# A change to a kernel

A Trainium2 kernel in Tile for eight cores. Each change is traced through the code before it is run; then its result is given, and at the end why.

## The inputs

From the reference program:

~~~python
D_MODEL = 1024
BATCH = 1
SEQ = 1024
DEPTH = 1
GDN_HEADS = 8
GDN_DK = 128
GDN_DV = 128
CONV_K = 4
CHUNK = 64
DSA_HEADS = 8
DSA_DH = 128
KV_RANK = 256
IDX_HEADS = 8
IDX_DIM = 64
TOPK_MAX = 256
Q_BLOCK = 128
NUM_BUCKETS = 32
MAX_DISTANCE = 128
EPS = 1e-6
GDN_W = GDN_HEADS * GDN_DV
DSA_W = DSA_HEADS * DSA_DH
SPLITS = (GDN_HEADS * GDN_DK, GDN_HEADS * GDN_DK, GDN_W,
          GDN_W, GDN_HEADS, GDN_HEADS,
          DSA_W, KV_RANK, DSA_W,
          IDX_HEADS * IDX_DIM, IDX_DIM, IDX_HEADS,
          2 * D_MODEL)
PROJ_W = sum(SPLITS)
kernel_name = 'hybrid_gdn_dsa_gated_merge_block'
_drawn_inputs = setup_float32
def setup_float32(seed: int = 0) -> dict:
    key = jax.random.key(0)
    ks = jax.random.split(key, 20)
    nrm = jax.random.normal
    D = D_MODEL
    x = nrm(ks[0], (BATCH, SEQ, D), jnp.float32)
    c = nrm(ks[1], (BATCH, D), jnp.float32)
    norm_g = 1.0 + 0.02 * nrm(ks[2], (DEPTH, D), jnp.float32)
    w_ada = nrm(ks[3], (DEPTH, D, 3 * D), jnp.float32) * D ** -0.5
    b_ada = 0.01 * nrm(ks[4], (DEPTH, 3 * D), jnp.float32)
    w_in = nrm(ks[5], (DEPTH, D, PROJ_W), jnp.float32) * D ** -0.5
    conv_w = nrm(ks[6], (DEPTH, CONV_K, 2 * GDN_HEADS * GDN_DK + GDN_W), jnp.float32) * CONV_K ** -0.5
    a_log = jnp.log(jax.random.uniform(ks[7], (DEPTH, GDN_HEADS), jnp.float32, 1.0, 16.0))
    dt = jnp.exp(jax.random.uniform(ks[8], (DEPTH, GDN_HEADS), jnp.float32,
                                    math.log(1e-3), math.log(1e-1)))
    dt_bias = jnp.log(jnp.expm1(dt))
    gdn_norm_g = 1.0 + 0.02 * nrm(ks[9], (DEPTH, GDN_DV), jnp.float32)
    w_o_gdn = nrm(ks[10], (DEPTH, GDN_W, D), jnp.float32) * GDN_W ** -0.5
    kv_norm_g = 1.0 + 0.02 * nrm(ks[11], (DEPTH, KV_RANK), jnp.float32)
    w_uk = nrm(ks[12], (DEPTH, KV_RANK, DSA_HEADS, DSA_DH), jnp.float32) * KV_RANK ** -0.5
    w_uv = nrm(ks[13], (DEPTH, KV_RANK, DSA_HEADS, DSA_DH), jnp.float32) * KV_RANK ** -0.5
    w_o_dsa = nrm(ks[14], (DEPTH, DSA_W, D), jnp.float32) * DSA_W ** -0.5
    w_out = nrm(ks[15], (DEPTH, D, D), jnp.float32) * D ** -0.5
    rel_bias = 0.5 * nrm(ks[16], (NUM_BUCKETS, DSA_HEADS), jnp.float32)
    final_g = 1.0 + 0.02 * nrm(ks[17], (D,), jnp.float32)
    return {'x': x, 'c': c, 'norm_g': norm_g, 'w_ada': w_ada, 'b_ada': b_ada, 'w_in': w_in,
            'conv_w': conv_w, 'a_log': a_log, 'dt_bias': dt_bias, 'gdn_norm_g': gdn_norm_g,
            'w_o_gdn': w_o_gdn, 'kv_norm_g': kv_norm_g, 'w_uk': w_uk, 'w_uv': w_uv,
            'w_o_dsa': w_o_dsa, 'w_out': w_out, 'rel_bias': rel_bias, 'final_g': final_g}
def setup_float32(seed=0):
    import zlib
    import numpy as np
    out = dict(_drawn_inputs(seed))
    spreads = {}
    factors = {'norm_g': 5.61,
     'b_ada': 6.559,
     'gdn_norm_g': 28.98,
     'kv_norm_g': 8.0,
     'rel_bias': 3.61,
     'final_g': 7.96}
    for name, (base, spread) in spreads.items():
        noise = np.random.default_rng([zlib.crc32(name.encode()), seed]).standard_normal(out[name].shape)
        drawn = base * np.exp(spread * noise) if base else spread * noise
        out[name] = __import__('jax').numpy.asarray(drawn.astype(out[name].dtype))
    for name, factor in factors.items():
        out[name] = (out[name] * factor).astype(out[name].dtype)
    return out
def setup_inputs():
    return {k: jnp.asarray(v).astype(jnp.bfloat16) for k, v in setup_float32(0).items()}
~~~

## The kernel

This version passes the check below. Parts that the changes do not touch are left out, as marked.

~~~python
import math
import numpy as np
import concourse.bass as bass
from concourse import mybir
from concourse.libnrt import PhysicalAddress, get_dma_mask_from_physical, logical_to_physical_core_id
dt = mybir.dt
F32, BF, HF = dt.float32, dt.bfloat16, dt.float16
ALU = mybir.AluOpType
ACTF = mybir.ActivationFunctionType
AX = mybir.AxisListType
GROUPS = [list(range(8))]
NEG = -1.0e30
EPS = 1e-6
N_BISECT = 12
NP = 4
QMAX = 16384.0
def input_shard_spec():
    eight = ("core_a", "core_b", "hbm")
    return {
        "w_ada": (None, None, eight),
        "b_ada": (None, eight),
        "a_log": (None, eight),
        "dt_bias": (None, eight),
    }
def _bucket(n):
    n = max(n, 0)
    if n < 16:
        return n
    v = 16 + int(np.float32(np.log(np.float32(n) / np.float32(16.0))) / np.float32(math.log(8.0)) * np.float32(16))
    return min(v, 31)
def _consts():
    i = np.arange(128)
    ident = np.eye(128, dtype=np.float32)
# ... lines 34 to 36 left out
    for s in (1, 2, 4, 8, 16, 32, 64):
        j, k = i[:, None], i[None, :]
        m = ((j // (2 * s) == k // (2 * s)) & ((j // s) % 2 == 0) & ((k // s) % 2 == 1)).astype(np.float32)
        lv.append(m)
    lv = np.concatenate(lv, 1).astype(np.float16)
    oh = np.zeros((8, 32, 376), np.float32)
    for c in range(8):
        for u in range(376):
            n = 128 + 8 * 15 + c - u
            if n >= 0:
                oh[c, _bucket(n), u] = 1.0
    tpos = (8 * i[:, None] + np.arange(8)[None, :]).astype(np.float32)
    sel = np.zeros((8, 16, 2), np.float16)
    for c in range(8):
        sel[c, c, 0] = 1
        sel[c, 8 + c, 1] = 1
    e48 = (np.arange(80)[:, None] % 16 == np.arange(16)[None, :]).astype(np.float16)
    oh4 = np.zeros((8, 4, 32, 376), np.float16)
    for g in range(4):
        oh4[:, g, :, 8 * g:] = oh[:, :, :376 - 8 * g]
    return c32, lv, oh4.reshape(8, 128, 376), tpos, sel, e48
def kernel(tc, ins, outs):
# ... lines 59 to 71 left out
    with es:
        const = es.enter_context(tc.sbuf_pool(name="const", bufs=1))
        wp = es.enter_context(tc.sbuf_pool(name="wp", bufs=1))
        act = es.enter_context(tc.sbuf_pool(name="act", bufs=1))
        ar = es.enter_context(tc.sbuf_pool(name="ar", bufs=1))
        wk = es.enter_context(tc.sbuf_pool(name="wk", bufs=2))
        ps = es.enter_context(tc.psum_pool(name="ps", bufs=3))
        psw = es.enter_context(tc.psum_pool(name="psw", bufs=2))
        QO, UO, CO = 30720, 38912, 45088
        def mm(tag="d"):
            return ps.tile([128, 512], F32, name="mm" + tag, tag=tag)
        def mmh(tag="d"):
            return ps.tile([128, 1024], HF, name="mmh" + tag, tag=tag)
        def half():
            return psw.tile([128, 512], F32, name="w", tag="w")
# ... lines 87 to 89 left out
        wrm = const.tile([128, 1], F32, name="wrm")
        nc.vector.memset(wrm[:], 0.0)
        nc.scalar.activation(wrm[:], wrm[:], ACTF.Silu)
        vec = const.tile([8, 128], BF, name="vec")
        dma(out=vec[:], in_=ins["c"].rearrange("o (k p) -> (o k) p", p=128))
        c32 = const.tile([128, 256], F32, name="c32")
# ... lines 96 to 98 left out
        wada = wp.tile([128, 8, 384], BF, name="wada", offset=0)
        wav = ins["w_ada"][0].rearrange("(k p) n -> p k n", p=128)
        dma(out=wada[:, 0:4], in_=wav[:, 0:4])
        xo = act.tile([128, 1024], BF, name="xo")
        dma(out=xo[:], in_=x.rearrange("(l r) d -> l r d", r=8)[:, bass.ds(pid, 1), :].rearrange("l r d -> l (r d)"))
        dma(out=wada[:, 4:8], in_=wav[:, 4:8])
        vec1 = const.tile([14, 128], BF, name="vec1")
# ... lines 106 to 114 left out
        wkv = wp.tile([128, 8, 272], BF, name="wkv", offset=6144)
        dma(out=wkv[:, :, 0:256], in_=wink[:, :, 5136:5392])
        wg = wp.tile([128, 8, 8, 128], BF, name="wg", offset=20992)
        wgv = w_in[:, 0:4096].rearrange("(k p) (g h n) -> p k g h n", p=128, g=4, h=8)
        dma(out=wg[:, :, 1], in_=wgv[:, :, 1, bass.ds(pid, 1), :].rearrange("p k h n -> p k (h n)"))
        wki = wp.tile([128, 8, 2, 64], BF, name="wki", offset=10752)
        gate0.append(dma(out=wki[:, :, 0], in_=wink[:, :, 6928:6992]))
        gate0.append(dma(out=wkv[:, :, 256:272], in_=wink[:, :, 4096:4112]))
        alog = const.tile([128, 2], BF, name="alog")
        adma(out=alog[:, 0:1], in_=ins["a_log"][:, :].broadcast_to([128, 1]))
        adma(out=alog[:, 1:2], in_=ins["dt_bias"][:, :].broadcast_to([128, 1]))
        tpos = const.tile([128, 1], F32, name="tpos")
        dma(out=tpos[:], in_=tpos_d[:, bass.ds(pid, 1)])
        sel = const.tile([16, 2], HF, name="sel")
        dma(out=sel[:], in_=sel_d[bass.ds(pid, 1), :, :].rearrange("o p n -> (o p) n"))
        vec2 = const.tile([12, 128], BF, name="vec2")
# ... lines 131 to 134 left out
        rb = const.tile([128, 2, 8], BF, name="rb")
# ... lines 136 to 138 left out
        oh = const.tile([128, 376], HF, name="oh")
        gate0.append(dma(out=oh[:], in_=oh_d[bass.ds(pid, 1), :, :].rearrange("o p n -> (o p) n")))
        gateh.append(dma(out=wg[:, :, 0], in_=wgv[:, :, 0, bass.ds(pid, 1), :].rearrange("p k h n -> p k (h n)")))
        wqi = wp.tile([128, 8, 512], BF, name="wqi", offset=12800)
        gate3.append(dma(out=wqi[:], in_=wink[:, :, 6416:6928]))
        wwi = wp.tile([128, 8, 8], BF, name="wwi")
        gate3.append(dma(out=wwi[:], in_=wink[:, :, 6992:7000]))
        for g in (2,):
            (gate0 if g == 0 else gate3).append(dma(out=wg[:, :, g], in_=wgv[:, :, g, bass.ds(pid, 1), :].rearrange("p k h n -> p k (h n)")))
        e48 = const.tile([80, 16], HF, name="e48")
        gate3.append(dma(out=e48[:], in_=e48_d[:, :]))
        lv = const.tile([128, 7, 128], HF, name="lv")
# ... lines 151 to 153 left out
        wuk = wp.tile([128, 2, 128], BF, name="wuk", offset=57856)
# ... lines 155 to 160 left out
        wuv = wp.tile([128, 2, 8, 128], BF, name="wuv", offset=53760)
        late.append(dma(out=wuv[:], in_=ins["w_uv"][0].rearrange("(t p) h d -> p t h d", p=128)))
        gate4 = []
        def wsq(n, o):
            v = ins[n][0].rearrange("(k p) n -> p k n", p=128)
            t = wp.tile([128, 8, 1024], BF, name=n, offset=o)
            for j in range(4):
                late.append(dma(out=t[:, 2 * j:2 * j + 2], in_=v[:, 2 * j:2 * j + 2]))
            return t
        wod = wsq("w_o_dsa", 0)
        wog = wsq("w_o_gdn", 37376)
        fg = const.tile([128, 1024], BF, name="fg")
# ... lines 173 to 176 left out
        def gate(dmas, on):
            for d in dmas:
                tc.add_manual_dep(d.ins, on.ins.name, mybir.DependencyInfo(mybir.DependencyClass.Sync, mybir.DependencyReason.DATA), reason="hold for the exchange")
        mhalf = const.tile([128, 16], F32, name="mhalf")
        nc.gpsimd.memset(mhalf[:], -0.5)
        identh = const.tile([128, 128], HF, name="identh")
        nc.vector.tensor_copy(identh[:], ident)
        identb = const.tile([128, 128], BF, name="identb")
        nc.vector.tensor_copy(identb[:], ident)
        negm = const.tile([128, 128], BF, name="negm")
        nc.vector.tensor_scalar(negm[:], tri, -1.0, -NEG, ALU.add, ALU.mult)
        ones32 = const.tile([128, 128], F32, name="ones32")
        nc.gpsimd.memset(ones32[:], 1.0)
        ones1 = const.tile([128, 1], BF, name="ones1")
        nc.gpsimd.memset(ones1[:], 1.0)
        io8 = const.tile([128, 8], F32, name="io8")
        nc.gpsimd.iota(io8[:], pattern=[[1, 8]], base=0, channel_multiplier=0, allow_small_or_imprecise_dtypes=True)
        esel = const.tile([128, 8, 8, 16], BF, name="esel")
        nc.gpsimd.tensor_copy(esel[:], identb[:].rearrange("p (b q) -> p b q", q=16).unsqueeze(2).broadcast_to([128, 8, 8, 16]))
        cols = const.tile([128, 34], F32, name="cols")
        pv = mmh()
        nc.tensor.transpose(pv[:, 0:8].bitcast(BF), vec[:], identb[0:8, 0:8])
        nc.vector.tensor_copy(cols[:, 0:8], pv[:, 0:8].bitcast(BF))
        sc = const.tile([128, 8], HF, name="sc")
        nc.scalar.activation(sc[:], cols[:, 0:8], ACTF.Silu)
        pv1 = mmh()
        nc.tensor.transpose(pv1[:, 0:14].bitcast(BF), vec1[:], identb[0:14, 0:14])
        nc.vector.tensor_copy(cols[:, 8:22], pv1[:, 0:14].bitcast(BF))
        def gather(dst, src, pat="R p f -> S p R f", rearr=False, stream=None, ns=None):
            with tc.collective(replica_groups=GROUPS, shared_outs=[dst], sems=1, stream=stream) as cc:
                (r,) = cc.sems
                kw = {"rearrange": pat} if rearr else {"repeat": pat}
                inc = cc.remote_dma_broadcast_einops(dst, src, remote_sem=r, **kw)
                cc.wait_inc(r, inc, acquire=[dst], expected_ns=ns)
        def rstd(out, ss, n, scale, eps):
            t = wk.tile([128, n], F32, name="rst%d" % n, tag="rst")
            nc.vector.tensor_scalar(t[:], ss, scale, eps, ALU.mult, ALU.add)
            nc.gpsimd.tensor_tensor(out, t[:], mhalf[:, 0:n], ALU.pow)
        junk = ar.tile([128, 1024], BF, name="junk", offset=QO)
        ssx = act.tile([128, 2], F32, name="ssx")
        nc.scalar.activation(junk[:, 0:512], xo[:, 0:512], ACTF.Square, accum_out=ssx[:, 0:1])
        nc.vector.scalar_tensor_tensor(junk[:, 512:1024], xo[:, 512:1024], 1.0, xo[:, 512:1024], ALU.mult, ALU.mult, accum_out=ssx[:, 1:2])
        nc.vector.tensor_add(ssx[:, 0:1], ssx[:, 0:1], ssx[:, 1:2])
        rx = act.tile([128, 1], F32, name="rx")
        rstd(rx[:], ssx[:, 0:1], 1, 1.0 / 1024, EPS)
        xr = wk.tile([128, 1024], HF, name="xr", tag="f4", bufs=2)
        for kk in range(2):
            nc.vector.tensor_scalar(xr[:, 512 * kk:512 * kk + 512], xo[:, 512 * kk:512 * kk + 512], rx[:], None, ALU.mult)
        xT = ar.tile([128, 1024], HF, name="xT", offset=QO + 2048)
        px = mmh("g")
# ... lines 227 to 231 left out
        hTa = ar.tile([128, 8, 1024], HF, name="hTa", offset=0)
# ... lines 233 to 237 left out
        mod_own = const.tile([128, 3], F32, name="mod_own")
        mo = nc.vector.tensor_add(mod_own[:], pm[:, 0:3], cols[:, 16:19])
        gate(gate0, mo)
        mod = const.tile([128, 8, 3], F32, name="mod")
        gather(mod[:], mod_own[:], ns=1200)
        modf = mod[:].rearrange("p r j -> p (r j)")
        gg = const.tile([128, 8], F32, name="gg")
        nc.vector.scalar_tensor_tensor(gg[:], modf[:, 8:16], 1.0, cols[:, 8:16], ALU.add, ALU.mult)
        alf = act.tile([128, 2], F32, name="alf")
        nc.gpsimd.tensor_copy(alf[:], alog[:])
        ea = act.tile([128, 1], F32, name="ea")
        nc.scalar.activation(ea[:], alf[:, 0:1], ACTF.Exp)
        nc.scalar.activation(wrm[:], ea[:], ACTF.Silu)
        hT = act.tile([128, 8, 128], HF, name="hT")
        for kt in range(8):
            o = px[:, 128 * kt:128 * kt + 128]
            if kt % 2 == 0:
                nc.vector.tensor_scalar(hT[:, kt], o, gg[:, kt:kt + 1], modf[:, kt:kt + 1], ALU.mult, ALU.add)
            else:
                lh = nc.scalar.activation(hT[:, kt], o, ACTF.Identity, bias=modf[:, kt:kt + 1], scale=gg[:, kt:kt + 1])
        gate(gate1, lh)
        gsm = const.tile([128, 8], HF, name="gsm")
        nc.gpsimd.tensor_scalar(gsm[:], modf[:, 16:24], 0.25, 0.0, ALU.mult, ALU.add)
        gd = nc.dram_tensor("gate_row", (1024,), HF)
        dma(out=gd.rearrange("(k p) -> p k", p=128), in_=gsm[:])
        gr = act.tile([128, 1024], HF, name="gr")
        late.append(dma(out=gr[:], in_=gd.rearrange("(o n) -> o n", o=1).broadcast_to([128, 1024])))
        nc.gpsimd.tensor_copy(wki[:, :, 1], wki[:, :, 0])
        kvo = act.tile([128, 512], HF, name="kvo")
        nc.gpsimd.memset(kvo[:, 384:512], 0.0)
        pc = mm()
        for k in range(8):
# ... lines 270 to 277 left out
        ssc = act.tile([128, 1], F32, name="ssc")
        nc.scalar.activation(junk[:, 0:256], pc[:, 0:256], ACTF.Square, accum_out=ssc[:])
        rc = act.tile([128, 1], F32, name="rc")
        rstd(rc[:], ssc[:], 1, 1.0 / 256, EPS)
        ckn = act.tile([128, 256], F32, name="ckn")
        nc.vector.tensor_scalar(ckn[:], pc[:, 0:256], rc[:], None, ALU.mult)
        pct = mm()
        for t in range(2):
            lkv = nc.tensor.transpose(pct[:, 128 * t:128 * t + 128], ckn[:, 128 * t:128 * t + 128], ident)
        for t in range(2):
            last = nc.vector.tensor_scalar(kvo[:, 128 * t:128 * t + 128], pct[:, 128 * t:128 * t + 128], cols[:, 19 + t:20 + t], None, ALU.mult)
        gate(gate3, last)
        kva = ar.tile([128, 8, 512], HF, name="kva", offset=16384)
        gather(kva[:], kvo[:], stream="kv", ns=4500)
        kvn = kva[:].rearrange("p r (s b q) -> p s b r q", s=4, b=8)
        ckN = act.tile([128, 2, 8, 128], HF, name="ckN")
        for t in range(2):
            nc.gpsimd.tensor_copy(ckN[:, t].rearrange("p b (r q) -> p b r q", r=8), kvn[:, t])
        kiN = act.tile([128, 8, 128], HF, name="kiN")
        nc.scalar.copy(kiN[:].rearrange("p b (r q) -> p b r q", r=8), kvn[:, 2])
        abN = act.tile([16, 8, 128], HF, name="abN")
        gate(gate2, nc.vector.tensor_copy(abN[:].rearrange("p b (q r) -> p b q r", r=8), kva[0:16, :, 384:512].rearrange("p r (b q) -> p b q r", b=8)))
        for kt in (0, 3):
            v = hTa[:, :, 128 * kt:128 * kt + 128]
            nc.scalar.activation(v, v, ACTF.Identity, bias=modf[:, kt:kt + 1], scale=gg[:, kt:kt + 1])
        v = hTa[:, :, 640:768]
        lhp = nc.gpsimd.tensor_scalar(v, v, gg[:, 5:6], modf[:, 5:6], ALU.mult, ALU.add)
        with tc.issue_after(last.ins):
            for kt in (1, 2, 4, 6, 7):
                v = hTa[:, :, 128 * kt:128 * kt + 128]
                lhv = nc.vector.tensor_scalar(v, v, gg[:, kt:kt + 1], modf[:, kt:kt + 1], ALU.mult, ALU.add)
        pv2 = mmh()
        nc.tensor.transpose(pv2[:, 0:12].bitcast(BF), vec2[:], identb[0:12, 0:12])
        nc.vector.tensor_copy(cols[:, 22:34], pv2[:, 0:12].bitcast(BF))
        dg = ar.tile([128, 12, 128], HF, name="dg", offset=CO + 4224)
        with tc.issue_after(lhp.ins):
          for i in range(12):
            nc.gpsimd.tensor_scalar(dg[:, i], identh[:], cols[:, 22 + i:23 + i], 0.0, ALU.mult, ALU.add)
        up = ar.tile([128, 3, 1028], HF, name="up", offset=UO)
        nc.gpsimd.memset(up[:, :, 0:4], 0.0)
        qkv = ar.tile([128, 4, 1024], HF, name="qkv", offset=QO)
        lastm = [None]
        def proj(g, hf, tag="d"):
            p = mm(tag)
            for i, k in enumerate((1, 2, 0, 5, 4, 6, 7, 3)):
                m = nc.tensor.matmul(p[:].rearrange("p (r n) -> p r n", r=4), wg[:, k, g], hTa[:, 4 * hf:4 * hf + 4, 128 * k:128 * k + 128], start=(i == 0), stop=(i == 7))
            lastm[0] = m
            return p
        with tc.issue_after(lkv.ins):
            for g in (1, 0):
                upv = up[:, g, 4:1028].rearrange("p (b q r) -> p r b q", b=8, r=8)
                for hf in range(2):
                    p = proj(g, hf, "g")
                    if hf == 0:
                        nc.vector.tensor_copy(upv[:, 0:4], p[:].rearrange("p (r b q) -> p r b q", r=4, b=8))
                    else:
                        nc.scalar.copy(upv[:, 4:8], p[:].rearrange("p (r b q) -> p r b q", r=4, b=8))
        lastq = lastm[0]
        with tc.issue_after(lastq.ins):
            qiT = act.tile([128, 4, 128], HF, name="qiT")
            pq = mm()
            for m in range(4):
                for k in range(8):
                    nc.tensor.matmul(pq[:, 128 * m:128 * m + 128], wqi[:, k, 128 * m:128 * m + 128], hT[:, k], start=(k == 0), stop=(k == 7))
            nc.scalar.activation(qiT[:].rearrange("p a b -> p (a b)"), pq[:], ACTF.Copy, scale=0.125)
            pwi = mm()
            for k in range(8):
                nc.tensor.matmul(pwi[:, 0:8], hT[:, k], wwi[:, k], start=(k == 0), stop=(k == 7))
            wis = act.tile([128, 8], F32, name="wis")
            nc.vector.tensor_copy(wis[:], pwi[:, 0:8])
            wab = act.tile([128, 8], F32, name="wab")
            nc.vector.tensor_scalar(wab[:], wis[:], -1.0, None, ALU.mult)
            nc.vector.tensor_max(wab[:], wab[:], wis[:])
            wsg = act.tile([128, 8], F32, name="wsg")
            nc.vector.tensor_scalar(wsg[:], wis[:], 0.0, None, ALU.is_ge)
            nc.vector.tensor_scalar(wsg[:], wsg[:], -2.0, 1.0, ALU.mult, ALU.add)
            dsg = act.tile([128, 8, 128], HF, name="dsg")
            for h in range(8):
                nc.gpsimd.tensor_scalar(dsg[:, h], identh[:], wsg[:, h:h + 1], 0.0, ALU.mult, ALU.add)
            kidx = wk.tile([128, 1024], F32, name="kidx", tag="f4", bufs=2)
            nc.gpsimd.iota(kidx[:].rearrange("p (b r q) -> p b r q", b=8, r=8), pattern=[[128, 8], [1, 8], [8, 16]], base=0, channel_multiplier=0, allow_small_or_imprecise_dtypes=True)
            cmask = const.tile([128, 1024], BF, name="cmask")
        with tc.issue_after(lhv.ins):
            nc.vector.tensor_scalar(cmask[:], kidx[:], tpos[:], -NEG, ALU.is_gt, ALU.mult)
        with tc.issue_after(lhv.ins):
            rbd = const.tile([128, 8], HF, name="rbd")
            nc.vector.tensor_sub(rbd[:], rb[:, 0], rb[:, 1])
            rsel = ar.tile([128, 4 * 132], HF, name="rsel", offset=CO)
            nc.gpsimd.memset(rsel[:], 0.0)
            for g in range(4):
                gs = slice(32 * g, 32 * g + 32)
                nc.vector.tensor_copy(
                    rsel[gs].rearrange("p (m x) -> p m x", x=132)[:, :, 0:128].rearrange("p m (h y) -> p m h y", y=16)[:, :, :, g],
                    rbd[gs].unsqueeze(1).broadcast_to([32, 4, 8]))
        with tc.issue_after(lastq.ins):
# ... lines 373 to 375 left out
            bias = const.tile([128, 256], HF, name="bias")
# ... lines 377 to 381 left out
        zz = act.tile([128, 2, 8], F32, name="zz")
        nc.vector.tensor_scalar(zz[:, 0], pabv[:, 0], alf[:, 1:2], None, ALU.add)
        nc.vector.tensor_scalar(zz[:, 1], pabv[:, 1], -1.0, None, ALU.mult)
        za = act.tile([128, 2, 8], F32, name="za")
        nc.vector.scalar_tensor_tensor(za[:], zz[:], -1.0, zz[:], ALU.mult, ALU.max)
        nc.scalar.activation(za[:], za[:], ACTF.Tanh, scale=0.5)
        epst = const.tile([128, 1], F32, name="epst")
        nc.gpsimd.memset(epst[:], EPS)
        halft = const.tile([128, 1], F32, name="halft")
        nc.gpsimd.memset(halft[:], 0.5)
        gp = nc.gpsimd
        ex = ar.tile([80, 16, 128], BF, name="ex", offset=20480)
        gp.tensor_copy(ex[:], e48[:].unsqueeze(2).broadcast_to([80, 16, 128]))
        sps = [half(), half()]
        for hf in range(2):
            for h in range(0, 8, 2):
# ... lines 398 to 402 left out
                for j in range(2):
                    rl = wk.tile([128, 512], HF, name="rl", tag="rl", bufs=4)
                    if j == 1:
                        lrelu = nc.scalar.activation(rl[:], pds[j][:], ACTF.Relu, scale=wab[:, h + j:h + j + 1])
                    else:
                        nc.vector.tensor_scalar(rl[:], pds[j][:], 0.0, wab[:, h + j:h + j + 1], ALU.max, ALU.mult)
                    nc.tensor.matmul(sps[hf][:], dsg[:, h + j], rl[:], start=(h + j == 0), stop=(h + j == 7))
        smx = act.tile([128, 1], F32, name="smx")
        smn = act.tile([128, 1], F32, name="smn")
        rm2 = act.tile([128, 4], F32, name="rm2")
        for hf in range(2):
# ... lines 414 to 417 left out
        tsb = wk.tile([128, 1024], F32, name="tsb", tag="f4", bufs=2)
        for hf in range(2):
            sl = slice(512 * hf, 512 * hf + 512)
            nc.vector.scalar_tensor_tensor(tsb[:, sl], sps[hf][:], smn[:], cmask[:, sl], ALU.subtract, ALU.add)
        rng = act.tile([128, 1], F32, name="rng")
        nc.vector.tensor_sub(rng[:], smx[:], smn[:])
        nc.vector.tensor_scalar(rng[:], rng[:], 1.0e-30, 1.0 / QMAX, ALU.max, ALU.mult)
        nc.vector.reciprocal(rng[:], rng[:])
        tq = act.tile([128, 1024], dt.int16, name="tq")
        nc.vector.tensor_scalar(tq[:], tsb[:], rng[:], 32000.0, ALU.mult, ALU.min)
        mid = act.tile([128, 1], F32, name="mid")
        nc.vector.memset(mid[:], 0.5 * QMAX)
        cnt = act.tile([128, 1], F32, name="cnt")
        stp = act.tile([128, 1], F32, name="stp")
        mb = act.tile([128, 1024], BF, name="mb")
        jc = mb
        def bisect(n):
            nc.vector.tensor_scalar(jc[:], tq[:], mid[:], None, ALU.is_le, ALU.add, accum_out=cnt[:])
            nc.vector.tensor_scalar(stp[:], cnt[:], 255.5, -QMAX * 0.5 ** n, ALU.is_ge, ALU.mult)
            nc.vector.scalar_tensor_tensor(mid[:], stp[:], QMAX * 0.5 ** min(n + 1, N_BISECT), mid[:], ALU.add, ALU.add)
        def threshold():
            usb = wk.tile([128, 1024], F32, name="usb", tag="f4", bufs=2)
            nc.vector.tensor_scalar(jc[:], tq[:], mid[:], None, ALU.is_le, ALU.add, accum_out=cnt[:])
            nc.vector.scalar_tensor_tensor(usb[:], tq[:], mid[:], tsb[:], ALU.is_le, ALU.mult)
            nc.vector.tensor_scalar(cnt[:], cnt[:], -256.0, 0.0, ALU.add, ALU.max)
            nc.vector.tensor_scalar(cnt[:], cnt[:], 7.0, None, ALU.min)
            m8 = act.tile([128, 8], F32, name="m8")
            nc.vector.max(m8[:], usb[:])
            j8 = act.tile([128, 8], F32, name="j8")
            thr = act.tile([128, 1], F32, name="thr")
            nc.vector.scalar_tensor_tensor(j8[:], io8[:], cnt[:], m8[:], ALU.is_equal, ALU.mult, accum_out=thr[:])
            nc.vector.tensor_scalar(mb[:], tsb[:], thr[:], NEG, ALU.is_gt, ALU.mult)
        for n in range(1, 8):
            bisect(n)
        with tc.issue_after(lrelu.ins):
            nc.scalar.activation(za[:], za[:], ACTF.Ln, scale=0.5, bias=halft[:])
            nc.scalar.activation(wrm[:], za[:, 0, 0:1], ACTF.Silu)
            sp = act.tile([128, 2, 8], F32, name="sp")
            nc.vector.scalar_tensor_tensor(sp[:], zz[:], 0.0, za[:], ALU.max, ALU.subtract)
            pdc = mm()
            nc.tensor.matmul(pdc[:, 0:8], tri, sp[:, 0], start=True, stop=True)
            nc.tensor.matmul(pdc[:, 8:16], ones32[:], sp[:, 0], start=True, stop=True)
            dd = act.tile([128, 2, 8], F32, name="dd")
            nc.vector.tensor_scalar(dd[:].rearrange("p a b -> p (a b)"), pdc[:, 0:16], ea[:], -1.0, ALU.mult, ALU.mult)
            l5 = act.tile([128, 5, 16], BF, name="l5")
            e16 = act.tile([128, 16], F32, name="e16")
            lr = act.tile([128, 16], F32, name="lr")
            gp.tensor_tensor(e16[:, 0:8], dd[:, 0], sp[:, 1], ALU.subtract)
            gp.tensor_scalar(e16[:, 8:16], dd[:, 0], 1.0, -0.5 * math.log(128.0), ALU.mult, ALU.add)
            gp.tensor_copy(l5[:, 0], e16[:])
            gp.tensor_tensor(lr[:], e16[:], l5[:, 0], ALU.subtract)
            gp.tensor_copy(l5[:, 1], lr[:])
            gp.tensor_tensor(lr[:], lr[:], l5[:, 1], ALU.subtract)
            gp.tensor_copy(l5[:, 2], lr[:])
        for g in (2,):
            upv = up[:, g, 4:1028].rearrange("p (b q r) -> p r b q", b=8, r=8)
            for hf in range(2):
                p = proj(g, hf, "d")
                if hf == 0:
                    nc.vector.tensor_copy(upv[:, 0:4], p[:].rearrange("p (r b q) -> p r b q", r=4, b=8))
                else:
                    nc.scalar.copy(upv[:, 4:8], p[:].rearrange("p (r b q) -> p r b q", r=4, b=8))
        sq = ar.tile([128, 2, 1024], BF, name="sq", offset=CO + 8192)
        for g in (1, 0, 2):
            for hf in range(2):
                pcv = mm("g")
                for j in range(4):
                    nc.tensor.matmul(pcv[:], dg[:, 3 * j + g], up[:, g, 512 * hf + 1 + j:512 * hf + 513 + j], start=(j == 0), stop=(j == 3))
                lsil = nc.scalar.activation(qkv[:, g, 512 * hf:512 * hf + 512], pcv[:], ACTF.Silu)
                if g < 2:
                    nc.gpsimd.tensor_mul(sq[:, g, 512 * hf:512 * hf + 512], qkv[:, g, 512 * hf:512 * hf + 512], qkv[:, g, 512 * hf:512 * hf + 512])
        pss = mm("g")
        for i in (1, 0):
            for b in range(8):
                nc.tensor.matmul(pss[:, 8 * (1 - i) + b:8 * (1 - i) + b + 1], sq[:, i, 128 * b:128 * b + 128], ones1[:], start=True, stop=True)
        with tc.issue_after(lsil.ins):
            lss = act.tile([128, 16], F32, name="lss")
            nc.scalar.activation(lss[:], pss[:, 0:16], ACTF.Ln, bias=epst[:])
            gp.tensor_scalar(lss[:], lss[:], -0.5, 0.0, ALU.mult, ALU.add)
            gp.tensor_copy(l5[:, 3], lss[:])
            gp.tensor_tensor(l5[:, 4], lss[:], l5[:, 3], ALU.subtract)
            plt = mmh("g")
            nc.tensor.transpose(plt[0:80, 0:128].bitcast(BF), l5[:].rearrange("p a b -> p (a b)"), identb[:])
            lT = act.tile([80, 128], BF, name="lT")
            nc.scalar.copy(lT[:], plt[0:80, 0:128].bitcast(BF))
            lk = act.tile([128, 8], F32, name="lk")
            lcat = act.tile([128, 4, 8], F32, name="lcat")
            gp.tensor_tensor(lk[:], lss[:, 0:8], dd[:, 0], ALU.subtract)
            gp.tensor_tensor(lcat[:, 0:2].rearrange("p a b -> p (a b)"), lss[:], e16[:], ALU.add)
            gp.tensor_tensor(lcat[:, 2], lk[:], dd[:, 1], ALU.add)
            gp.tensor_copy(lcat[:, 3], dd[:, 1])
            ecat = act.tile([128, 4, 8], F32, name="ecat")
            nc.scalar.activation(ecat[:], lcat[:], ACTF.Exp)
            beta = act.tile([128, 8], F32, name="beta")
            nc.scalar.activation(beta[:], sp[:, 1], ACTF.Exp, scale=-1.0)
        Yf = ar.tile([128, 8, 128], HF, name="Yf", offset=CO)
        atT = ar.tile([128, 8, 128], HF, name="atT", offset=CO + 2048)
        id4 = identh[:].unsqueeze(1).broadcast_to([128, 4, 128])
        def expo(which, hf, tag):
            pe = mm(tag)
            nc.tensor.matmul(pe[:].rearrange("p (a b) -> p a b", a=4), identb[:], negm[:].unsqueeze(1).broadcast_to([128, 4, 128]), start=True, stop=False)
            for b4 in range(4):
                nc.tensor.matmul(pe[:, 128 * b4:128 * b4 + 128], ex[:, 8 * which + 4 * hf + b4], lT[:], start=False, stop=(b4 == 3))
            e = wk.tile([128, 512], F32, name="eE", tag="eE", bufs=3)
            for b4 in range(4):
                b = 4 * hf + b4
                nc.scalar.activation(e[:, 128 * b4:128 * b4 + 128], pe[:, 128 * b4:128 * b4 + 128], ACTF.Exp, bias=lk[:, b:b + 1])
            return e
        bX, bY, bB = [None, None], [None, None], [None, None]
        for hf in range(2):
            pkk = mm("g")
            for b4 in range(4):
                b = 4 * hf + b4
                nc.tensor.matmul(pkk[:, 128 * b4:128 * b4 + 128], qkv[:, 1, 128 * b:128 * b + 128], qkv[:, 1, 128 * b:128 * b + 128], start=True, stop=True)
            e = expo(0, hf, "g")
            B = wk.tile([128, 4, 128], HF, name="B", tag="B", bufs=2)
            nc.vector.tensor_mul(B[:].rearrange("p a b -> p (a b)"), pkk[:], e[:])
            bB[hf] = B
            B0 = wk.tile([128, 4, 128], HF, name="B0", tag="B0", bufs=2)
            nc.vector.tensor_mul(B0[:], B[:], lv[:, 0].unsqueeze(1).broadcast_to([128, 4, 128]))
            p1 = mm("g")
            for b4 in range(4):
                nc.tensor.matmul(p1[:, 128 * b4:128 * b4 + 128], B0[:, b4], identh[:], start=True, stop=True)
            X = wk.tile([128, 4, 128], HF, name="X", tag="X", bufs=4)
            nc.vector.tensor_sub(X[:], id4, p1[:].rearrange("p (a b) -> p a b", a=4))
            Y = wk.tile([128, 4, 128], HF, name="Y", tag="Y", bufs=4)
            nc.vector.tensor_sub(Y[:], id4, B0[:])
            bX[hf], bY[hf] = X, Y
        kvb = ar.tile([128, 8, 2, 128], HF, name="kvb", offset=CO + 4096)
        kd = ar.tile([128, 8, 128], HF, name="kd", offset=CO + 8192)
        for s in range(1, 7):
            for hf in range(2):
                X, Y = bX[hf], bY[hf]
                Bs = wk.tile([128, 4, 128], HF, name="Bs", tag="Bs", bufs=5)
                nc.gpsimd.tensor_mul(Bs[:], bB[hf][:], lv[:, s].unsqueeze(1).broadcast_to([128, 4, 128]))
                pm1 = half()
                for b4 in range(4):
                    nc.tensor.matmul(pm1[:, 128 * b4:128 * b4 + 128], Bs[:, b4], X[:, b4], start=True, stop=True)
                M1 = wk.tile([128, 4, 128], HF, name="M1", tag="M1", bufs=2)
                nc.scalar.activation(M1[:].rearrange("p a b -> p (a b)"), pm1[:], ACTF.Copy, scale=-1.0)
                if s < 6:
                    pX = mm("g")
                    for b4 in range(4):
                        nc.tensor.matmul(pX[:, 128 * b4:128 * b4 + 128], Y[:, b4], M1[:, b4], start=True, stop=True)
                    Xn = wk.tile([128, 4, 128], HF, name="X", tag="X", bufs=4)
# ... lines 563 to 568 left out
                if s < 6:
                    Yn = wk.tile([128, 4, 128], HF, name="Y", tag="Y", bufs=4)
                    nc.scalar.copy(Yn[:].rearrange("p a b -> p (a b)"), pY[:])
                    bX[hf], bY[hf] = Xn, Yn
                else:
                    nc.scalar.copy(Yf[:, 4 * hf:4 * hf + 4].rearrange("p a b -> p (a b)"), pY[:])
            if s == 1:
# ... lines 576 to 579 left out
            if s in (1, 2):
                for hf in (s - 1,):
                    e = expo(1, hf, "g")
                    pkq = mm("g")
                    for b4 in range(4):
                        b = 4 * hf + b4
                        nc.tensor.matmul(pkq[:, 128 * b4:128 * b4 + 128], qkv[:, 1, 128 * b:128 * b + 128], qkv[:, 0, 128 * b:128 * b + 128], start=True, stop=True)
                    nc.vector.tensor_mul(atT[:, 4 * hf:4 * hf + 4].rearrange("p a b -> p (a b)"), pkq[:], e[:])
            if s == 3:
                pt = mmh("g")
                for b in range(8):
                    nc.tensor.transpose(pt[:, 128 * b:128 * b + 128], qkv[:, 1, 128 * b:128 * b + 128], identh[:])
                ptv = pt[:].rearrange("p (b n) -> p b n", b=8)
                nc.vector.tensor_mul(kvb[:, :, 0], ptv, ecat[:, 0].unsqueeze(2).broadcast_to([128, 8, 128]))
                nc.vector.tensor_mul(kd[:], ptv, ecat[:, 2].unsqueeze(2).broadcast_to([128, 8, 128]))
            if s == 4:
                pt2 = mmh("g")
                for b in range(8):
                    nc.tensor.transpose(pt2[:, 128 * b:128 * b + 128], qkv[:, 2, 128 * b:128 * b + 128], identh[:])
                nc.vector.tensor_mul(kvb[:, :, 1], pt2[:].rearrange("p (b n) -> p b n", b=8), beta[:].unsqueeze(2).broadcast_to([128, 8, 128]))
        for hf in range(2):
# ... lines 601 to 603 left out
            eq = wk.tile([128, 512], HF, name="eq", tag="eE", bufs=3)
            nc.scalar.activation(eq[:], pe[:], ACTF.Exp)
            sl = slice(512 * hf, 512 * hf + 512)
            nc.vector.tensor_mul(qkv[:, 0, sl], qkv[:, 0, sl], eq[:])
        on = ar.tile([128, 8, 128], HF, name="on", offset=CO + 6144)
        oas = ar.tile([128, 8, 128], BF, name="oas", offset=UO + 4096)
        jg = dsg[:, 0]
        for b in range(1, 7):
            nc.gpsimd.tensor_scalar(dsg[:, b], identh[:], ecat[:, 3, b:b + 1], 0.0, ALU.mult, ALU.add)
        oss = act.tile([128, 8], F32, name="oss")
        ro = act.tile([128, 8], F32, name="ro")
        WU = ar.tile([128, 8, 2, 128], HF, name="WU", offset=UO)
# ... lines 616 to 620 left out
        AT = ar.tile([128, 8, 128], HF, name="AT", offset=CO + 10240)
        for hf in range(2):
            p = mm("g")
            for b4 in range(4):
                nc.tensor.matmul(p[:, 128 * b4:128 * b4 + 128], WU[:, 4 * hf + b4, 0], kd[:, 4 * hf + b4], start=True, stop=True)
            nc.scalar.activation(AT[:, 4 * hf:4 * hf + 4].rearrange("p a b -> p (a b)"), p[:], ACTF.Copy, scale=-1.0)
        SS = []
        pSs = [mm("g"), mm("g")]
        for b in range(7):
# ... lines 630 to 634 left out
            n16 = wk.tile([128, 128], HF, name="S16", tag="S16", bufs=7)
            nc.vector.tensor_copy(n16[:], pS)
            SS.append(n16)
        for hf in range(2):
            p = mm("g")
            for b4 in range(4):
                nc.tensor.matmul(p[:, 128 * b4:128 * b4 + 128], WU[:, 4 * hf + b4, 0], atT[:, 4 * hf + b4], start=True, stop=True)
            sl = slice(512 * hf, 512 * hf + 512)
            nc.vector.tensor_sub(qkv[:, 0, sl], qkv[:, 0, sl], p[:])
        pos = []
        for hf in range(2):
            po = mm("g")
            pos.append(po)
            for b4 in range(4):
# ... lines 649 to 651 left out
                if b > 0:
                    nc.tensor.matmul(o, qkv[:, 0, 128 * b:128 * b + 128], SS[b - 1][:], start=False, stop=True)
                nc.scalar.activation(jg, o, ACTF.Square, accum_out=oss[:, b:b + 1])
        pend = tc.cur_priority
        wukT = act.tile([128, 2, 128], BF, name="wukT")
        pu = mmh()
        for t in range(2):
            nc.tensor.transpose(pu[:, 128 * t:128 * t + 128].bitcast(BF), wuk[:, t], identb[:])
        nc.vector.tensor_scalar(wukT[:].rearrange("p t n -> p (t n)"), pu[:, 0:256].bitcast(BF), 128.0 ** -0.5, None, ALU.mult)
        qbT = ar.tile([128, 1024], HF, name="qbT", offset=24576)
        for hf in range(2):
            p = proj(4, hf)
            nc.any.tensor_copy(qbT[:, 512 * hf:512 * hf + 512], p[:])
        qls = ar.tile([128, 8, 2, 128], HF, name="qls", offset=16384)
# ... lines 666 to 670 left out
        qlr = act.tile([128, 8, 2, 128], HF, name="qlr")
        gather(qlr[:].rearrange("p h t n -> p h (t n)"), qls[:].rearrange("p h t n -> p h (t n)"), "R p S f -> S p R f", True, stream="q", ns=1000)
        qlT = act.tile([128, 2, 8, 8, 16], HF, name="qlT")
# ... lines 674 to 681 left out
        olT = ar.tile([128, 2, 8, 8, 16], HF, name="olT", offset=16384)
        held = {}
        def attend_a(b):
            PP = wk.tile([128, 2, 1024], HF, name="PP", tag="f4", bufs=2)
            P, PT = PP[:, 0], PP[:, 1]
            st = wk.tile([128, 10], F32, name="st", tag="st")
            nmx, sm, fr, nm = st[:, 0:2], st[:, 2:4], st[:, 4:6], st[:, 6:10]
            spans = [(c0, min(c0 + 4, b + 1)) for c0 in range(0, b + 1, 4)]
            for i, (c0, c1) in enumerate(spans):
                L = half()
# ... lines 692 to 694 left out
                for kb in range(max(c0, b - 1), c1):
                    bo = 128 if kb == b else 0
                    nc.tensor.matmul(L[:, 128 * (kb - c0):128 * (kb - c0) + 128], identh[:], bias[:, bo:bo + 128], start=False, stop=False)
                nc.tensor.matmul(o, esel[:, b].rearrange("p h q -> p (h q)"), mb[:, 128 * c0:128 * c1], start=False, stop=True)
                nc.vector.tensor_reduce(nmx[:, i:i + 1], o, AX.X, ALU.max, negate=True)
                nc.scalar.activation(P[:, 128 * c0:128 * c1], o, ACTF.Exp, bias=nmx[:, i:i + 1], accum_out=sm[:, i:i + 1])
            if len(spans) == 2:
                nc.vector.tensor_tensor(nm[:, 0:1], nmx[:, 0:1], nmx[:, 1:2], ALU.min)
                nc.scalar.activation(fr, nmx, ACTF.Exp, bias=nm[:, 0:1], scale=-1.0)
                nc.vector.scalar_tensor_tensor(nm[:, 2:4], fr, 1.0, sm, ALU.mult, ALU.mult, accum_out=nm[:, 1:2])
                nc.vector.reciprocal(nm[:, 1:2], nm[:, 1:2])
                nc.vector.tensor_scalar(fr, fr, nm[:, 1:2], None, ALU.mult)
            else:
                nc.vector.reciprocal(fr[:, 0:1], sm[:, 0:1])
            held[b] = (PP, P, PT, fr, spans)
        def attend_b(b):
            PP, P, PT, fr, spans = held[b]
            pp = mmh()
            n = 128 * (b + 1)
            for i, (c0, c1) in enumerate(spans):
                nc.vector.tensor_scalar(P[:, 128 * c0:128 * c1], P[:, 128 * c0:128 * c1], fr[:, i:i + 1], None, ALU.mult)
                for kb in range(c0, c1):
                    nc.tensor.transpose(pp[:, 128 * kb:128 * kb + 128], P[:, 128 * kb:128 * kb + 128], identh[:])
# ... lines 718 to 723 left out
        def fill_z(hf):
            p = proj(3, hf)
            th = wk.tile([128, 512], HF, name="th", tag="rl", bufs=4)
            nc.scalar.activation(th[:], p[:], ACTF.Tanh, scale=0.5)
            nc.vector.scalar_tensor_tensor(qkv[:, 3, 512 * hf:512 * hf + 512], th[:], 1.0, p[:], ALU.add, ALU.mult)
        zgs = ar.tile([128, 8, 384], HF, name="zgs", offset=24576)
        def fill_zb(hf):
            p = proj(5, hf)
            th = wk.tile([128, 512], HF, name="th", tag="rl", bufs=4)
            nc.scalar.activation(th[:], p[:], ACTF.Tanh, scale=0.5)
            nc.vector.scalar_tensor_tensor(zgs[:, 4 * hf:4 * hf + 4, 0:128], th[:].rearrange("p (r n) -> p r n", r=4), 1.0, p[:].rearrange("p (r n) -> p r n", r=4), ALU.add, ALU.mult)
        def fill_g(r2):
            p = mm()
            for j in range(2):
                for k in range(8):
                    nc.tensor.matmul(p[:, 256 * j:256 * j + 256].rearrange("p (g n) -> p g n", g=2), hTa[:, 2 * r2 + j, 128 * k:128 * k + 128], wg[:, k, 6:8], start=(k == 0), stop=(k == 7))
            nc.scalar.activation(zgs[:, 2 * r2:2 * r2 + 2, 128:384], p[:].rearrange("p (r n) -> p r n", r=2), ACTF.Tanh, scale=0.5)
        fill_z(0)
        fill_z(1)
# ... lines 743 to 750 left out
        zgr = act.tile([128, 8, 384], HF, name="zgr")
# ... lines 752 to 759 left out
        for h4 in range(2):
            c4 = slice(4 * h4, 4 * h4 + 4)
            rstd(ro[:, c4], oss[:, c4], 4, 1.0 / 128, EPS)
            nc.vector.tensor_mul(on[:, c4], pos[h4][:].rearrange("p (b n) -> p b n", b=4), ro[:, c4].unsqueeze(2).broadcast_to([128, 4, 128]))
# ... lines 764 to 766 left out
            loas = nc.vector.scalar_tensor_tensor(
                oas[:].rearrange("p r (b q) -> p r b q", b=8)[:, :, c4],
                poT[:, 0:512].rearrange("p (b q r) -> p r b q", b=4, r=8), cols[:, 21:22],
                qkv[:, 3].rearrange("p (r b q) -> p r b q", r=8, b=8)[:, :, c4], ALU.mult, ALU.mult)
        gate(gate4, loas)
        oaT = act.tile([128, 8, 128], BF, name="oaT")
        gather(oaT[:], oas[:], "R p S f -> S p R f", True, stream="o", ns=1500)
        hp2.__exit__(None, None, None)
        for b in (3, 2, 1, 0):
            attend_a(b)
            attend_b(b + 1)
        attend_b(0)
        mbv = ar.tile([128, 1024], BF, name="mbv", offset=QO)
        mga = ar.tile([128, 1024], BF, name="mga", offset=QO + 2048)
        for i in range(2):
            sl = slice(512 * i, 512 * i + 512)
            p = mm("g")
            for h in range(8):
                nc.tensor.matmul(p[:], oaT[:, h], wog[:, h, sl], start=(h == 0), stop=(h == 7))
            nc.vector.scalar_tensor_tensor(mga[:, sl].rearrange("p (h n) -> p h n", h=4), zgr[:, 4 * i:4 * i + 4, 128:256], 1.0, p[:].rearrange("p (h n) -> p h n", h=4), ALU.add, ALU.mult)
        obg = ar.tile([128, 8, 128], BF, name="obg", offset=UO)
        for hh in range(2):
# ... lines 789 to 803 left out
        mT = ar.tile([128, 8, 128], BF, name="mT", offset=CO)
# ... lines 805 to 815 left out
        yf = ar.tile([128, 1024], F32, name="yf", offset=CO + 6144)
        junk2 = ar.tile([128, 1024], BF, name="junk2", offset=QO)
        ssy = act.tile([128, 4], F32, name="ssy")
# ... lines 819 to 829 left out
        sst = act.tile([128, 1], F32, name="sst")
        nc.vector.tensor_add(sst[:], ssy[:, 0:1], ssy[:, 2:3])
        ry = act.tile([128, 1], F32, name="ry")
        rstd(ry[:], sst[:], 1, 1.0 / 1024, EPS)
        nc.vector.tensor_mul(yf[:, sl], o, fg[:, sl])
        yo = ar.tile([128, 1024], BF, name="yo", offset=CO + 10240)
# ... lines 836 to 838 left out
        fin = wp.tile([128, NP, 8, 1024 // NP], BF, name="fin", offset=0)
        def route(src, node):
            dst = logical_to_physical_core_id(src - src % 8, node, trn_type="TRN2")
            own = logical_to_physical_core_id(src, node, trn_type="TRN2")
            return PhysicalAddress.from_phys(dst), get_dma_mask_from_physical(own, dst)
# ... lines 844 to 859 left out
~~~

## The check

Each version is built for the chip and then run in the instruction-level simulator with its race detector on. The run must end, and the outputs must be finite and agree with the reference within bounds. A version can fail by a data race, a semaphore race, a deadlock, NaN or inf, wrong values, a read of memory that it has not written, or a refusal by the build. The simulator fills memory that was never written with NaN and refuses most reads of bytes that still belong to an earlier tile. Tile gives a tile its slot at its first write; tiles of one tag take their slots in the order in which the code first writes them, while other ready work may be reordered; a deadlock over slots is found when the kernel is built.

## Change 1, to the kernel above

~~~diff
--- before.py
+++ after.py
@@ -311,7 +311,7 @@
         nc.vector.tensor_copy(cols[:, 22:34], pv2[:, 0:12].bitcast(BF))
         dg = ar.tile([128, 12, 128], HF, name="dg", offset=CO + 4224)
         with tc.issue_after(lhp.ins):
-          for i in range(12):
+          for i in (0, 1, 3, 4, 6, 7, 9, 10):
             nc.gpsimd.tensor_scalar(dg[:, i], identh[:], cols[:, 22 + i:23 + i], 0.0, ALU.mult, ALU.add)
         up = ar.tile([128, 3, 1028], HF, name="up", offset=UO)
         nc.gpsimd.memset(up[:, :, 0:4], 0.0)
@@ -478,7 +478,7 @@
                 else:
                     nc.scalar.copy(upv[:, 4:8], p[:].rearrange("p (r b q) -> p r b q", r=4, b=8))
         sq = ar.tile([128, 2, 1024], BF, name="sq", offset=CO + 8192)
-        for g in (1, 0, 2):
+        for g in (1, 0):
             for hf in range(2):
                 pcv = mm("g")
                 for j in range(4):
@@ -486,6 +486,19 @@
                 lsil = nc.scalar.activation(qkv[:, g, 512 * hf:512 * hf + 512], pcv[:], ACTF.Silu)
                 if g < 2:
                     nc.gpsimd.tensor_mul(sq[:, g, 512 * hf:512 * hf + 512], qkv[:, g, 512 * hf:512 * hf + 512], qkv[:, g, 512 * hf:512 * hf + 512])
+        def vconv(hf):
+            sl = slice(512 * hf, 512 * hf + 512)
+            acc = None
+            for j in range(4):
+                src = up[:, 2, 512 * hf + 1 + j:512 * hf + 513 + j]
+                w = cols[:, 24 + 3 * j:25 + 3 * j]
+                nxt = wk.tile([128, 512], HF, name="cv", tag="rl", bufs=4)
+                if j == 0:
+                    nc.gpsimd.tensor_scalar(nxt[:], src, w, 0.0, ALU.mult, ALU.add)
+                else:
+                    nc.gpsimd.scalar_tensor_tensor(nxt[:], src, w, acc[:], ALU.mult, ALU.add)
+                acc = nxt
+            nc.scalar.activation(qkv[:, 2, sl], acc[:], ACTF.Silu)
         pss = mm("g")
         for i in (1, 0):
             for b in range(8):
@@ -510,6 +523,8 @@
             nc.scalar.activation(ecat[:], lcat[:], ACTF.Exp)
             beta = act.tile([128, 8], F32, name="beta")
             nc.scalar.activation(beta[:], sp[:, 1], ACTF.Exp, scale=-1.0)
+        vconv(0)
+        vconv(1)
         Yf = ar.tile([128, 8, 128], HF, name="Yf", offset=CO)
         atT = ar.tile([128, 8, 128], HF, name="atT", offset=CO + 2048)
         id4 = identh[:].unsqueeze(1).broadcast_to([128, 4, 128])
~~~

### Trace

1. Hunks in order.
 - Hunk 1: the `dg` fill runs over i in (0, 1, 3, 4, 6, 7, 9, 10) in place of 0..11. It touches the `dg` tile at CO+4224 and columns of `cols`.
 - Hunk 2: the matmul convolution loop drops g=2. Two `mm("g")` tiles and two Silu activations go, and `lsil` now names the g=0, hf=1 activation.
 - Hunk 3: `vconv(hf)` is defined, with Pool arithmetic on `up[:, 2]`, `wk` tiles under tag "rl" (bufs=4), and a Silu into `qkv[:, 2]`.
 - Hunk 4: `vconv(0)` and `vconv(1)` are called after `beta` and before `Yf`.

2. Which `dg` slices are still read? The surviving matmul takes `dg[:, 3 * j + g]`. For g=1, j=0..3 this gives 1, 4, 7, 10; for g=0 it gives 0, 3, 6, 9. The union is exactly the filled set. Slices 2, 5, 8, 11 were read only for g=2, and that loop body is gone, so no unwritten slice reaches the PE.

3. Weights for g=2. The old slice 3j+2 used `cols[:, 22 + i:23 + i]` with i=3j+2, which is column 24+3j. The new `cols[:, 24 + 3 * j:25 + 3 * j]` gives 24, 27, 30, 33. The tile has 34 columns, and `cols[:, 22:34]` is written from `pv2` earlier. The last slice 33:34 is in bounds and written. The tap and channel assignment is unchanged.

4. Source windows. `up` is [128, 3, 1028].
 - hf=0: j=0 reads 1:513, j=3 reads 4:516.
 - hf=1: j=0 reads 513:1025, j=3 reads 516:1028, the end of the row.
 The bounds match those of the removed matmul. Elements 0:4 come from `nc.gpsimd.memset(up[:, :, 0:4], 0.0)`, for all three groups. Elements 4:1028 of group 2 come from the `for g in (2,)` block through `upv[:, 0:4]` on VectorE and `upv[:, 4:8]` on ScalarE, both before the new calls in program order. Are the odd HF starts legal? Element 1 is byte 2, a multiple of the element size, which satisfies the operand start rule on the SBUF page.

5. The arithmetic. At j=0 `tensor_scalar(src, w, 0.0, mult, add)` gives src·w. At j=1, 2, 3 `scalar_tensor_tensor(src, w, acc, mult, add)` gives src·w + acc. After four trips `acc` is the full four-tap sum, and Silu writes `qkv[:, 2, sl]`, the same function and range as before. Rounding differs: partial sums are now stored in HF three times before the last, while the weight stays fp32 instead of HF. Each rounding is about 2^-11 relative. The convolution inputs are normalised projections and the taps have spread 0.5, so values stay small, far below fp16's limit. Outputs are finally bf16, a coarser rounding. No wrong-value fault follows.

6. Slots of tag "rl". The tiles are [128, 512] HF, 1024 bytes per partition, the same as `rl` and `th`, so the tag does not grow.
 - The index loop first-writes 16 `rl` tiles, each freed after its `sps` matmul.
 - `vconv(0)` takes four and `vconv(1)` four more.
 - Four `th` tiles come later.
 Within a chain, trip j reads tile j-1 and writes tile j, so two are live. `vconv(1)` j=0 can take the slot of `vconv(0)` j=0 once its last reader, `vconv(0)` j=1, an earlier Pool instruction, has finished. `vconv(1)` j=3 can take the slot of `vconv(0)` j=3 once its reader, the Silu, has finished. That Silu depends only on `acc` and the earlier use of `qkv[:, 2]`; nothing in it waits on `vconv(1)`. No cycle over slots.

7. Does Pool-to-Pool order lose data? The GPSIMD page warns that consecutive Pool instructions do not fence different Q7 cores. Here each core reads only its own 16 partitions of `acc`, as all operands start at partition 0. Tile also tracks the read-after-write on `acc` and makes the semaphores.

8. Readers of the result and reusers of `up`. `qkv[:, 2]` is next read by the s == 4 transposes into `pt2`, after the calls in code, so they depend on the Silu. `WU` at UO and `oas` at UO+4096 overlay `up`. `up` now has Pool readers, so its release waits for them before `WU` is written; the old PE readers play no part. `kvb` (CO+4096) and `kd` (CO+8192) overlay `dg` and `sq`, whose readers only shrink in number.

9. The moved `lsil`. `with tc.issue_after(lsil.ins)` now follows the g=0 Silu on ScalarE. `lss` reads `pss`, which needs `sq` groups 0 and 1 only, produced from those same Silus. The edge points backwards, so no cycle. The Silu of `vconv` is traced after the Ln and Exp calls; a function from another set needs a table load, at a cost in time only.

10. PSUM and banks. Removing two "g" tiles shortens the ring use; `pss` takes the next slot. No Pool instruction has a PSUM operand: `src`, `w`, `acc` and `nxt` are all SBUF.

11. Is `nc.gpsimd.scalar_tensor_tensor` legal? Printed code issues that form only on `nc.vector`. On Pool it shows `tensor_scalar` with a pointer scalar and two-input `tensor_tensor`/`tensor_mul`. The new call joins one fp32 pointer scalar with two HF SBUF tensors. The ops mult and add are ordinary, and every start partition is 0. The Trainium skill does not say whether Pool takes the fused form, so neither legality nor refusal is shown. This remains the open risk. `gpsimd.tensor_scalar` at j=0 has the form of the `dg` fill.

12. Forecast. Indices, bytes, slots and order all close. The riskiest new access is the Pool read of `up[:, 2]` before `WU` overlays it, closed by program order of `vconv` ahead of `WU` and Tile's release of `up`. The only fault left standing is a possible H for the fused Pool instruction. A pass is somewhat likelier, with H as the alternative.

Verdict before the run: it passes the check (chance of passing: 56 in 100).

### Result

The version was refused by the build.

~~~text
ValueError: I-760: Engine Pool is invalid for TensorScalarPtr instruction. Must be DVE. A scalar_tensor_tensor runs only on the Vector engine (DVE), and the compiler refuses the program. Use nc.vector.scalar_tensor_tensor
~~~

## Trying a fix

Step 11 left this open: the refused TensorScalarPtr on Engine Pool is `nc.gpsimd.scalar_tensor_tensor` in `vconv`, issued for taps 1, 2 and 3. The repair needs an engine that takes the fused form; `nc.vector` does, without another product tile or rounding, and keeps the convolution off TensorE.

~~~diff
--- before.py
+++ after.py
@@ -497,5 +497,5 @@
                     nc.gpsimd.tensor_scalar(nxt[:], src, w, 0.0, ALU.mult, ALU.add)
                 else:
-                    nc.gpsimd.scalar_tensor_tensor(nxt[:], src, w, acc[:], ALU.mult, ALU.add)
+                    nc.vector.scalar_tensor_tensor(nxt[:], src, w, acc[:], ALU.mult, ALU.add)
                 acc = nxt
             nc.scalar.activation(qkv[:, 2, sl], acc[:], ACTF.Silu)
~~~

Six fused taps move to VectorE, where the kernel already issues this form; tap 0 stays on Pool. All operands start at partition 0, and the "rl" tag keeps four slots of 1024 bytes. Tile orders the new Pool-to-VectorE read and the reuse of `up`. What remains is the rounding of `acc` to fp16 and a scheduling fault that the refusal hid. Neither looks likely, so a pass is expected. Chance of passing: 88 in 100.

The patched version passed the check.

The run confirms that moving the six fused taps to `nc.vector` cures the fault; the patched version was not run on a chip. The group 2 convolution stays off TensorE. Given up is most of its Pool placement: only the two j = 0 products remain there, so each chain now passes from Pool to VectorE. The try says that the repair needs an engine that takes the fused form, but that is too strong: a split into `tensor_scalar` and `tensor_tensor` on Pool would also avoid the refused form, at the price of another rounding. The run does not test any other hunk alone.

## Why change 1 failed

The deciding rule, that a fused `scalar_tensor_tensor` runs only on the Vector engine, comes from the build's message. Before the change the group 2 taps were matmuls on TensorE, and every printed instruction of the fused form was on `nc.vector`, so the rule was never met. Shapes, dtypes, slots and values play no part in the refusal.

On a chip. The build refuses this version, so no program exists and nothing reaches a chip.

The trace in hindsight. Step 11 asked the right question, then left it open, "neither legality nor refusal is shown", and step 12 leaned to a pass. Step 11 treated the fused form as a small extension of ordinary ops, "The ops mult and add are ordinary", although an engine's support is decided per form. The printed kernel gave evidence: in the decay and norm arithmetic the work on `gp` is written as separate `tensor_scalar`, `tensor_tensor` and `tensor_copy` calls. That pattern is no proof, but a new form on Pool should have outweighed the closed steps.

Steps 5 and 6 hold. Step 8 is wrong in two details: the matmuls for groups 1 and 0 still read `up` on the PE, so its release waits for those readers as well as the new ones, and the readers of `sq` stay the same in number, since only `dg` loses some. Step 12 is wrong that `WU` overlays `up[:, 2]`: `WU` covers 4096 bytes from UO, while group 2 of `up` starts 4112 bytes past UO, so of `WU` and `oas` it is `oas` at UO+4096 that lands on it. None of these details bears on the refusal.

To carry over. When a change moves arithmetic to Pool, check each instruction form, not just its ALU ops, against those that Pool is shown to take; a `scalar_tensor_tensor` belongs on the Vector engine, and on Pool one with mult and add, as here, can be split into `tensor_scalar` and `tensor_tensor`.
